# A change to a kernel

A Trainium2 kernel in raw Bass. Each change is traced through the code before it is run; then its result is given, and at the end why.

## The inputs

From the reference program:

~~~python
D_MODEL = 2048
BATCH = 1
SEQ = 256
DEPTH = 1
CHUNK = 64
Q_BLOCK = 128
FOX_HEADS = 8
FOX_HEAD_DIM = 128
DIFF_HEADS = 8
DIFF_QK_DIM = 64
DIFF_HEAD_DIM = 2 * DIFF_QK_DIM
ROPE_DIM = DIFF_QK_DIM // 4
ROPE_THETA = 500000.0
D_FF = 5504
CONV_WIDTH = 3
EPS = 1e-6
NEG_INF = -1e30
FOX_W = FOX_HEADS * FOX_HEAD_DIM
DIFF_W = DIFF_HEADS * DIFF_HEAD_DIM
MIX_W = FOX_W + DIFF_W
IN_COLS = 3 * FOX_W + FOX_HEADS + 3 * DIFF_W
kernel_name = "hybrid_fox_diffattn_convffn"
_drawn_inputs = setup_inputs
def setup_inputs(seed: int = 0) -> dict:
    key = jax.random.key(seed)
    ks = jax.random.split(key, 20)
    f32 = jnp.float32
    nrm = lambda k, shape, s: jax.random.normal(k, shape, f32) * s
    gain = lambda k, shape: 1.0 + 0.02 * jax.random.normal(k, shape, f32)
    return {
        "x": jax.random.normal(ks[0], (BATCH, SEQ, D_MODEL), f32),
        "norm1_g": gain(ks[1], (DEPTH, D_MODEL)),
        "w_in": nrm(ks[2], (DEPTH, D_MODEL, IN_COLS), D_MODEL ** -0.5),
        "b_forget": 3.0 + 0.5 * jax.random.normal(ks[3], (DEPTH, FOX_HEADS), f32),
        "fox_q_g": gain(ks[4], (DEPTH, FOX_HEAD_DIM)),
        "fox_k_g": gain(ks[5], (DEPTH, FOX_HEAD_DIM)),
        "diff_q_g": gain(ks[6], (DEPTH, DIFF_QK_DIM)),
        "diff_k_g": gain(ks[7], (DEPTH, DIFF_QK_DIM)),
        "lam_q1": nrm(ks[8], (DEPTH, DIFF_QK_DIM), 0.1),
        "lam_k1": nrm(ks[9], (DEPTH, DIFF_QK_DIM), 0.1),
        "lam_q2": nrm(ks[10], (DEPTH, DIFF_QK_DIM), 0.1),
        "lam_k2": nrm(ks[11], (DEPTH, DIFF_QK_DIM), 0.1),
        "diff_subln_g": gain(ks[12], (DEPTH, DIFF_HEAD_DIM)),
        "w_out": nrm(ks[13], (DEPTH, MIX_W, D_MODEL), MIX_W ** -0.5),
        "norm2_g": gain(ks[14], (DEPTH, D_MODEL)),
        "w_up": nrm(ks[15], (DEPTH, D_MODEL, 2 * D_FF), D_MODEL ** -0.5),
        "conv_w": nrm(ks[16], (DEPTH, CONV_WIDTH, 2 * D_FF), CONV_WIDTH ** -0.5),
        "conv_b": nrm(ks[17], (DEPTH, 2 * D_FF), 0.02),
        "w_down": nrm(ks[18], (DEPTH, D_FF, D_MODEL), D_FF ** -0.5),
    }
def setup_inputs(seed=0):
    import zlib
    import numpy as np
    out = dict(_drawn_inputs(seed))
    spreads = {}
    factors = {'norm1_g': 2.754,
     'fox_q_g': 8.0,
     'fox_k_g': 8.0,
     'diff_q_g': 4.749,
     'diff_k_g': 5.14,
     'lam_k1': 8.0,
     'lam_q2': 8.0,
     'diff_subln_g': 5.8,
     'norm2_g': 4.179,
     'conv_b': 4.385}
    for name, (base, spread) in spreads.items():
        noise = np.random.default_rng([zlib.crc32(name.encode()), seed]).standard_normal(out[name].shape)
        drawn = base * np.exp(spread * noise) if base else spread * noise
        out[name] = __import__('jax').numpy.asarray(drawn.astype(out[name].dtype))
    for name, factor in factors.items():
        out[name] = (out[name] * factor).astype(out[name].dtype)
    return out
~~~

## The kernel

This version passes the check below. Parts that the changes do not touch are left out, as marked.

~~~python
from contextlib import ExitStack
import numpy as np
import concourse.bass as bass
from concourse import mybir
F32 = mybir.dt.float32
F32R = mybir.dt.float32r
ALU = mybir.AluOpType
ACT = mybir.ActivationFunctionType
AX_X = mybir.AxisListType.X
P = 128
S, D, F = 256, 2048, 5504
H = 8
HD = 128
HEADS = 2 * H
M = S // P
KT = D // P
FT = F // P
QKV = 3 * HD
CHUNK, ROPE_HALF, DQK = 64, 8, 64
EPS = 1e-6
NEG = -1e30
LAMBDA_INIT = 0.2
RING = 4
# ... lines 24 to 30 stand in the diff
FULL = FT // BATCH
LAST = FT - FULL * BATCH
# ... lines 33 to 40 left out
BLOCK = 512
HALF = BLOCK // 2
OUT_BLOCKS = D // BLOCK
TILES = BLOCK // P
BLOCKS = [(m, blk) for blk in range(2) for m in range(M)]
SROW = P + S
TW = 8 * 4 * ROPE_HALF
C_TRIG, C_ID, C_DM, C_FM, C_END = np.cumsum([0, 8 * ROPE_HALF, P, SROW, SROW]).tolist()
# ... lines 49 to 52 left out
B_T, B_S, B_O = 4, 5, 7
UP_BANKS = [[0, 1, 2, 3], [4, 5, 6, 7]]
PAIR = [(h, b) for b in range(3) for h in (0, 1)] + [(0, 3)] + [(h, c - h) for c in range(4, 8) for h in (0, 1)] + [(1, 7)]
# ... lines 56 to 72 stand in the diff
        def sem(name):
            return ctx.enter_context(nc.semaphore(name))
        ps = ctx.enter_context(nc.psum_tensor("ps", [P, 8 * 512], F32))
        raw = sb("raw", RING * PW)
        w_hi = sb("w_hi", RING * PW, F32R)
        w_lo = sb("w_lo", RING * PW, F32R)
# ... lines 79 to 88 left out
        xs = sb("xs", KT * 2 * S, F32R, stack=up_in)
        with ExitStack() as att:
            def sa(name, cols, dt=F32, parts=P):
                return sb(name, cols, dt, parts, att)
            with ExitStack() as early:
                raw_ahead = sb("raw_ahead", AHEAD * W0, stack=early)
            mixed = sa("mixed", KT * 2 * S, F32R)
# ... lines 96 to 117 left out
            r1 = sa("r1", M)
# ... lines 119 to 123 left out
            sg = sa("sg", 1)
            with ExitStack() as early:
                xtok = sb("xtok", M * D, stack=early)
            cbc = sa("cbc", H * S)
            s_sb = sa("s_sb", 2 * SROW)
# ... lines 129 to 135 stand in the diff
        a_s = sb("a_s", RING * 2 * S, F32R, stack=hidden)
        ut, utT = [sb(n, M * 2 * UW, stack=hidden) for n in ("ut", "utT")]
# ... lines 138 to 148 left out
        w_first, hi_first, lo_first = sem("w_first"), sem("hi_first"), sem("lo_first")
        chunk_ready, fox_landed, fox_ready = sem("chunk_ready"), sem("fox_landed"), sem("fox_ready")
        r1_in, r1_ln, r1_guess, r1_sq, r1_half = [sem("r1_" + n) for n in ("in", "ln", "guess", "sq", "half")]
        rstd_in, rstd_ln, rstd_guess, rstd_sq = [sem("rstd_" + n) for n in ("in", "ln", "guess", "sq")]
        ors_in, ors_ln, ors_guess, ors_sq, ors_half = [sem("ors_" + n) for n in ("in", "ln", "guess", "sq", "half")]
        r2_in, r2_ln, r2_guess, r2_sq, r2_half = [sem("r2_" + n) for n in ("in", "ln", "guess", "sq", "half")]
        xhi_ready, xs_ready = sem("xhi_ready"), sem("xs_ready")
        xsum_done, xsum_added = sem("xsum_done"), sem("xsum_added")
        r1_ready, eps_ready = sem("r1_ready"), sem("eps_ready")
        hi_ready, split_done, piece_used = sem("hi_ready"), sem("split_done"), sem("piece_used")
# ... lines 159 to 163 left out
        p_turned, p_stored, p_landed, p_copied = sem("p_turned"), sem("p_stored"), sem("p_landed"), sem("p_copied")
        tp_done, qkT_ready, s_done = sem("tp_done"), sem("qkT_ready"), sem("s_done")
# ... lines 166 to 172 stand in the diff
        z_abs, z_ln = sem("z_abs"), sem("z_ln")
        head_bias, z_raw = sem("head_bias"), sem("z_raw")
# ... lines 175 to 182 left out
        def bank(b, lo=0, n=512):
            return ps[:, b * 512 + lo:b * 512 + lo + n]
        def f32(ap):
            return ap.bitcast(F32)
        def slot(t, s, n=PW, at=0):
            return t[:, s * PW + at:s * PW + at + n]
# ... lines 189 to 198 left out
        def tile(t, i, n=S, width=S, at=0):
            return t[:, bass.ds(i * width + at, n)]
        def weave(ap):
# ... lines 202 to 207 stand in the diff
            return ap.rearrange("p (j k) -> p k j", k=2)
        def down_bank(o, m, blk):
# ... lines 210 to 216 left out
        def x1_block(o, m, blk, at=0, n=BLOCK):
# ... lines 218 to 220 left out
        ident = const[:, C_ID:C_ID + P]
        block = ctx.enter_context(nc.Block())
        @block.sync
        def _(sp):
# ... lines 225 to 244 left out
            def in_pieces(i):
                for b in range(RING):
                    sp.wait_ge(split_done, i * RING + (b - RING + 1))
                    sp.dma_start(slot(raw, b, W1), win_d[bass.ds(i * (RING * P) + (b - 8) * P, P), :]
                                 ).then_inc(raw_landed[b], 16)
            def load_piece(g):
                sp.wait_ge(split_done, g - RING + 1)
                if g < IN_PIECES:
                    sp.dma_start(slot(raw, g % RING, W1), win_d[(g - 8) * P:(g - 7) * P, :]).then_inc(raw_landed[g % RING], 16)
# ... lines 254 to 256 left out
            def store_p(f):
                sp.wait_ge(p_turned, bounced(f))
                if f > P0:
                    sp.wait_ge(p_landed, 64 * bounced(f - 1))
                sp.dma_start(p_d, pdT[:]).then_inc(p_stored, 16)
            def read_p(f):
                sp.wait_ge(p_stored, 16 * bounced(f))
                if P0 < f <= H + 1:
                    sp.wait_ge(p_copied, bounced(f - 1))
                if f > H + 1:
                    sp.wait_ge(pv_done, f - 1)
# ... lines 268 to 273 stand in the diff
                    sp.wait_ge(xs_ready, KT)
                sp.dma_start(xT[:, c * PW:(c + 1) * PW], xtok_d[m][:, k * PW:(k + 1) * PW]).then_inc(x_again, 16)
            sp.dma_start(const[:, 0:C_EARLY], const_d[:, 0:C_EARLY]).then_inc(const_landed, 16)
            with sp.Fori(4, 2 * P0 + 2) as i:
                in_pieces(i)
            for f in range(P0, HEADS):
                for b in range(8):
# ... lines 281 to 289 stand in the diff
                        read_p(f)
# ... lines 291 to 301 left out
            def rest_pieces(first, stop, w):
                with sp.Fori(first // RING, stop // RING) as i:
                    for b in range(RING):
                        sp.wait_ge(split_done, i * RING + (b - RING + 1))
# ... lines 306 to 310 left out
            for g in range(ALL_PIECES // RING * RING, ALL_PIECES):
                sp.wait_ge(split_done, g - RING + 1)
# ... lines 313 to 326 left out
        def _(pe):
            def mm3_tokens(p, W, kt, s, k2):
                wh, wl = weave(slot(w_hi, s, W, k2 * W)), weave(slot(w_lo, s, W, k2 * W))
                for m in range(M):
                    o = bank(2 * p + m, 0, W)
                    xh = xs[:, kt * 2 * S + m * P:kt * 2 * S + (m + 1) * P]
                    xl = xs[:, kt * 2 * S + S + m * P:kt * 2 * S + S + (m + 1) * P]
# ... lines 334 to 346 left out
            def scores(f, kind):
                pe.wait_ge(qkT_ready, f)
                rows = [slice(0, P)] if kind == "fox" else [slice(c * DQK, (c + 1) * DQK) for c in range(2)]
                for qb in range(M):
                    for c, r in enumerate(rows):
                        w = (qb + 1) * P
                        last = pe.matmul(bank(B_S + c, qb * P, w), qkT[r, qb * P:(qb + 1) * P], qkT[r, S:S + w], start=True,
                                         stop=True, skip_group_check=True)
                last.then_inc(s_done, 1)
            def prob_transposes(f, kind):
                pe.wait_ge(p_ready, f)
                src = s_sb if kind == "fox" else pd
# ... lines 359 to 375 stand in the diff
                pe.matmul(bank(B_O, P, P), pT[:, P:S], v[0], start=False, stop=False, skip_group_check=True)
                pe.matmul(bank(B_O, P, P), pT[:, S:SROW], v[1], start=False, stop=True,
# ... lines 378 to 394 stand in the diff
                    last = pe.transpose(ps[0:H, B_T * 512 + m * P:B_T * 512 + (m + 1) * P],
                                        z[:, 5 * M * H + m * H:5 * M * H + (m + 1) * H], ident)
                last.then_inc(c_turned, 1)
            def attention_steps(f, p, kind, b, at):
                if b == at.get("turn"):
                    transposes(f, p, kind)
                if b == at["scores"]:
                    scores(f, kind)
# ... lines 403 to 409 stand in the diff
                    pe.wait_ge(evac_done, f * 4 - 4)
                for k2 in range(2):
                    last = mm3_tokens(par, QKV, 2 * b + k2, b % RING, k2)
                last.then_inc(piece_used, 1)
            def frame(f, par, kind, at=None, trail=False, forget=False, spill=False):
                for b in range(8):
                    projection(f, par, b)
                    if trail and b == TRAIL_AT["values"]:
# ... lines 418 to 425 stand in the diff
            pe.wait_ge(ones_set, 1)
# ... lines 427 to 438 stand in the diff
                last.then_inc(piece_used, 1)
            for b in range(8):
# ... lines 441 to 448 left out
                if b == 6:
                    pe.wait_ge(rowmax_done, 1)
                    scores(2, "diff")
                    prob_transposes(1, "diff")
                if b == 7:
# ... lines 454 to 472 stand in the diff
            frame(H + 2, 0, "fox", BLOCK_AT, spill=True)
            with pe.Fori(H // 2 + 1, H - 1) as i:
                frame(i * 2 + 1, 1, "fox", BLOCK_AT, spill=True)
                frame(i * 2 + 2, 0, "fox", BLOCK_AT, spill=True)
            frame(HEADS - 1, 1, "fox", BLOCK_AT, spill=True)
            def out_piece(blk, b):
                g = 8 * blk + b
                pe.wait_ge(split_done, OUT0 + g + 1)
                if b == 0 and blk < 2:
                    pe.wait_ge(evac_done, 4 * (HEADS - 1 + blk))
                for k2 in range(2):
                    kt = 2 * b + k2
                    if blk == 0 and kt >= KT - 2:
                        pe.wait_ge(mixlo_done, kt + 1)
                    wh, wl = [weave(slot(w, g % RING, BLOCK, k2 * BLOCK)) for w in (w_hi, w_lo)]
                    for m in range(M):
                        xh, xl = [tile(mixed, kt, P, 2 * S, m * S + h * P) for h in range(2)]
                        o = bank(2 * blk + m)
                        pe.matmul(o, xh, wh, start=(kt == 0), stop=False, skip_group_check=True)
                        pe.matmul(o, xh, wl, start=False, stop=False, skip_group_check=True)
                        last = pe.matmul(o, xl, wh, start=False, stop=(kt == KT - 1), skip_group_check=True)
# ... lines 494 to 504 stand in the diff
            def up_piece(nb, k, banks, w):
                pe.wait_ge(split_done, nb * KT + (UP0 + k + 1))
                for m in range(M):
                    xh, xl = [xs[:, k * 2 * S + m * S + h * P:k * 2 * S + m * S + (h + 1) * P] for h in range(2)]
                    for gv in range(2):
                        o = bank(banks[2 * m + gv], 0, w)
                        wh, wl = [weave(slot(t, k % RING, w, gv * w)) for t in (w_hi, w_lo)]
# ... lines 512 to 570 left out
        def _(act):
# ... lines 572 to 606 left out
            def move_qk(f, c):
# ... lines 608 to 610 left out
                src = qnT[32 * i:32 * (i + 1), :].rearrange("p (m n j t) -> p m n j t", m=M, n=2, j=4)[:, :, :, jj]
# ... lines 612 to 615 left out
            def exps(f, kind):
                act.wait_ge(negmax_done, f)
                for c in range(1 if kind == "fox" else 2):
                    for qb in range(2):
                        lo, n = c * SROW + qb * P, P * (1 + qb)
# ... lines 621 to 624 left out
            def copy_pT(f, unscaled=False):
                act.wait_ge(pt_done, pe_turned(f))
                if unscaled:
                    act.wait_ge(r1_ready, 1)
                    act.activation(pT[:, 0:S], bank(B_T, 0, S), ACT.Copy, scale=r1[:, 0:1])
# ... lines 630 to 647 stand in the diff
                    last = act.activation(osq[:, m * P:(m + 1) * P], bank(B_O, m * P, P), ACT.Square,
                                          accum_out=oss[:, m:m + 1])
                last.then_inc(osq_done, 1)
            def out_guess(f):
                guess_rsqrt(org[:], oms[:], ors_in, ors_ln, ors_guess, f)
            def attention_steps(f, kind, b, at):
                if b == at.get("turn"):
                    copy_qkT(f, kind)
                if b == at["scores"]:
                    exps(f, kind)
# ... lines 658 to 671 stand in the diff
                        act.activation(z[:, m * H:(m + 1) * H], z[:, m * H:(m + 1) * H], ACT.Copy,
                                       scale=r1[:, m:m + 1]).then_inc(z_evac, 1)
# ... lines 674 to 684 left out
            def frame(f, par, kind, next_kind, at=None, trail=False, last=False, forget=False, blocks=False, spill=False):
                for b in range(8):
                    if b == 7:
                        evacuate(f * 8 + 8, par, par)
                        if next_kind == "diff" or blocks:
                            head_norm(f + 1, next_kind)
# ... lines 691 to 696 stand in the diff
                        for c in range(*MOVES.get(b, (0, 0))):
                            move_qk(f, c)
                        if b == at["scores"]:
# ... lines 700 to 707 stand in the diff
                        forget_steps(b)
            def first_pair(g):
                h, b = PAIR[g]
                if g < HALVED:
                    half = (W1 if h else W0) // 2
                    for k in range(2):
# ... lines 714 to 719 left out
                        act.activation(slot(w_hi, g, half, k * half), slot(raw, g, half, k * half),
                                       ACT.Copy).then_inc(hi_ready if k else hi_first, 1)
# ... lines 722 to 728 left out
                act.activation(slot(w_hi, g % RING, w), first_raw(g, w), ACT.Copy).then_inc(hi_ready, 1)
# ... lines 730 to 747 left out
            for b in range(8):
                if b == 7:
                    exps(2, "diff")
# ... lines 751 to 761 left out
                    exps(1, "diff")
                    copy_qkT(2, "diff")
                if b == 6:
                    copy_pT(1, unscaled=True)
                if b == 7:
                    head_norm(3, "diff")
            for b in range(8):
# ... lines 769 to 790 stand in the diff
            frame(H + 1, 1, "fox", "fox", DIFF_AT, trail=True)
            frame(H + 2, 0, "fox", "fox", BLOCK_AT, blocks=True, spill=True)
            with act.Fori(H // 2 + 1, H - 1) as i:
                frame(i * 2 + 1, 1, "fox", "fox", BLOCK_AT, blocks=True, spill=True)
# ... lines 795 to 801 left out
            def move_x1(blk, c):
# ... lines 803 to 807 left out
                src = turned_block(blk)[32 * i:32 * (i + 1), :]
                src = src.rearrange("p (m n j t) -> p m n j t", m=M, n=TILES, j=4)[:, :, :, jj]
                dst = x1f[32 * jj:32 * (jj + 1), :].rearrange("p (n m t) -> p m n t", n=TILES, m=M)[:, :, :, 32 * i:32 * (i + 1)]
                act.activation(dst, src, ACT.Copy).then_inc(x1_moved, 1)
            def x1_hi(n):
                act.wait_ge(x1_moved, (n // TILES + 1) * 16)
                act.activation(part(tile(xs, n, 2 * S, 2 * S), 0), by_half(tile(x1f, n % TILES)), ACT.Copy,
                               scale=tile(vec, n, 1, 1, V_G2)).then_inc(x1hi_done, 1)
# ... lines 816 to 824 left out
            def out_split(g):
# ... lines 826 to 836 stand in the diff
                    x1_steps(blk - 1, b)
            def evacuate_up(pb, m, par, w):
                act.wait_ge(piece_used, pb * KT + (UP0 + KT))
                if not (isinstance(pb, int) and pb == 0):
                    act.wait_ge(u_turned, pb * 2)
                for gv in range(2):
                    at = (2 * m + gv) * w
                    act.activation(ut[:, at:at + w], bank(UP_BANKS[par][2 * m + gv], 0, w), ACT.Copy,
                                   scale=r2[:, m:m + 1]).then_inc(u_evac, 1)
            def move_up(pb, c, par, w):
# ... lines 847 to 853 left out
                src = utT[32 * i:32 * (i + 1), 0:2 * n * P].rearrange("p (m n j t) -> p m n j t", m=M, n=n, j=4)[:, :, :, jj]
                dst = uT[32 * jj:32 * (jj + 1), par * 2 * BATCH * UB:(par * 2 * BATCH + n) * UB].rearrange("p (n q) -> p n q", q=UB)
                dst = dst[:, :, 2:UB].rearrange("p n (m t) -> p m n t", m=M)[:, :, :, 32 * i:32 * (i + 1)]
                act.activation(dst, src, ACT.Copy).then_inc(u_moved, 1)
            def conv_tap2(pb, t, gate, par, tiles):
# ... lines 859 to 862 left out
                act.activation(conv_half(y2_t, t % 2, gate), pre_conv(par, t if gate else tiles + t, 2), ACT.Identity,
                               scale=tile(conv, i, 1, 8, off + 2), bias=tile(conv, i, 1, 8, off + 3)
# ... lines 865 to 946 left out
        def _(dve):
# ... lines 948 to 1027 left out
            def normalise(f, kind, first=False):
# ... lines 1029 to 1043 left out
                dve.scalar_tensor_tensor(out=rll[:], in0=lsum[:, 0:2], scalar=lams[:, 1:2], in1=rl[:, 2:4], op0=ALU.mult,
                                         op1=ALU.mult).then_inc(lrecip_done, 1)
                dve.wait_ge(lrecip_done, f)
                for qb in range(2):
                    lo, w = qb * P, P * (1 + qb)
# ... lines 1049 to 1052 left out
            def turn_p(f, kind):
                src = s_sb[:, 0:SROW] if kind == "fox" else pd[:]
                dve.wait_ge(p_ready, f)
                if not (isinstance(f, int) and f == P0):
                    dve.wait_ge(p_stored, f * 16 - 16 * P0)
                dve.transpose(pdT[:].rearrange("p (j s t) -> p j s t", j=4, s=3),
                              src.rearrange("p (s j t) -> p j s t", j=4, s=3)).then_inc(p_turned, 1)
            def out_stats(f):
                dve.wait_ge(osq_done, f)
                dve.scalar_tensor_tensor(out=oms[:], in0=oss[:], scalar=1.0 / HD, in1=tile(le, f % 2, M, M), op0=ALU.mult,
                                         op1=ALU.add).then_inc(ors_in, 1)
            def norm_o(f):
                newton(ors[:], oms[:], org[:], onm[:], ors_guess, f, ors_sq, ors_half, ors_done)
                dve.wait_ge(ors_done, f)
# ... lines 1067 to 1081 stand in the diff
                    dve.wait_ge(cbc_landed, 16)
                    dve.wait_ge(cq_landed, 16)
                for qb in range(2):
                    lo, w = qb * P, P * (1 + qb)
# ... lines 1086 to 1089 left out
                last.then_inc(head_bias, H + 1 if first else 1)
            def z_part(i):
                return z[:, i * M * H:(i + 1) * M * H]
            def before_split(f, kind, b, at, trail=False, p_blocks=False):
                if b == at["scores"]:
                    row_maxima(f, kind)
                if b == at["scores"] + 1:
# ... lines 1097 to 1113 stand in the diff
                                  None, ALU.mult)
                dve.scalar_tensor_tensor(out=qsc[:], in0=vec[:, V_DQ:V_DQ + 1], scalar=float(DQK) ** 0.5,
                                         in1=vec[:, V_DK:V_DK + 1], op0=ALU.mult, op1=ALU.mult).then_inc(gains_ready, 1)
                dve.tensor_scalar(sg[:], vec[:, V_SG:V_SG + 1], 1.0 - LAMBDA_INIT, None, ALU.mult)
# ... lines 1118 to 1122 left out
            def mean_square_x():
# ... lines 1124 to 1126 left out
                dve.tensor_scalar(rms_in[:], rms_in[:], 1.0 / D, EPS, ALU.mult, ALU.add).then_inc(r1_in, 1)
                dve.wait_ge(r1_in, 1)
                dve.tensor_scalar(eps_q[:], rms_in[:], DQK * EPS, None, ALU.mult).then_inc(eps_ready, 1)
            def rms_x():
                newton(r1[:], rms_in[:], r1g[:], nt1[:], r1_guess, 1, r1_sq, r1_half, r1_ready)
            def lam():
                dve.wait_ge(lam_exp, 1)
                dve.tensor_tensor(lams[:, 0:1], lams[:, 3:4], lams[:, 2:3], ALU.subtract).then_inc(par_step, 1)
# ... lines 1135 to 1144 left out
            def forget_log():
                dve.wait_ge(z_ln, 1)
                dve.tensor_tensor(z_part(5), z_part(4), z_part(0), ALU.subtract).then_inc(nlf_ready, 1)
# ... lines 1148 to 1158 left out
            def frame(f, p, kind, next_kind, at=None, trail=False, last=False, forget=False, turn=False, spill=False,
                      p_blocks=True):
                for b in range(8):
                    before_split(f, kind, b, at, trail, p_blocks)
                    if b == 7:
                        norm_stats(f + 1, next_kind)
                        if p_blocks and at is BLOCK_AT:
                            turn_p(f, kind)
                        norm_apply(f + 1, 1 - p, next_kind)
                    if forget and b == FORGET_AT["log"]:
                        forget_log()
# ... lines 1170 to 1175 stand in the diff
                    if forget:
                        forget_steps(b)
            def first_pair(g):
# ... lines 1179 to 1181 left out
                if g < HALVED:
                    half = (W1 if h else W0) // 2
                    for k in range(2):
                        if h == 0:
                            x_lo(2 * b + k)
                        dve.wait_ge(hi_ready if k else hi_first, g + 1)
                        dve.tensor_tensor(slot(w_lo, g, half, k * half), slot(raw, g, half, k * half),
                                          f32(slot(w_hi, g, half, k * half)),
                                          ALU.subtract).then_inc(split_done if k else lo_first, 1)
# ... lines 1191 to 1195 left out
                dve.wait_ge(hi_ready, g + 1)
                dve.tensor_tensor(slot(w_lo, g % RING, w), first_raw(g, w), f32(slot(w_hi, g % RING, w)),
                                  ALU.subtract).then_inc(split_done, 1)
# ... lines 1199 to 1214 left out
            for b in range(8):
                if b == 3:
                    row_maxima(1, "diff")
                if b == 5:
                    normalise(1, "diff", first=True)
                if b == 6:
                    dve.wait_ge(p_ready, 1)
                    row_maxima(2, "diff")
# ... lines 1223 to 1228 stand in the diff
                    norm_apply(2, 1, "diff")
                if b == 2:
                    lam()
                if b == 7:
# ... lines 1233 to 1247 stand in the diff
                if b == 0:
# ... lines 1249 to 1257 stand in the diff
            frame(H + 2, 1, "fox", "fox", BLOCK_AT, turn=True, spill=True)
# ... lines 1259 to 1265 stand in the diff
                    dve.wait_ge(x_again, 64)
                for m in range(M):
                    x1 = x1_block(0, m, blk)
                    dve.tensor_tensor(x1, bank(2 * blk + m), x1, ALU.add).then_inc(x1_done, 1)
# ... lines 1270 to 1275 left out
            def x1_lo(n):
                dve.wait_ge(x1hi_done, n + 1)
                xst = tile(xs, n, 2 * S, 2 * S)
                dve.scalar_tensor_tensor(out=part(xst, 1), in0=by_half(tile(x1f, n % TILES)), scalar=tile(vec, n, 1, 1, V_G2),
                                         in1=part(f32(xst), 0), op0=ALU.mult,
                                         op1=ALU.subtract).then_inc(h2_ready, 1)
# ... lines 1282 to 1287 left out
            def out_split(g):
                split_lo(OUT0 + g, g % RING)
# ... lines 1290 to 1296 stand in the diff
                for b in range(8):
# ... lines 1298 to 1307 left out
            def conv_taps(pb, t, gate, par, tiles):
# ... lines 1309 to 1311 left out
                dve.scalar_tensor_tensor(out=y1, in0=pre_conv(par, n, 1), scalar=tile(conv, i, 1, 8, c + 1),
                                         in1=y1, op0=ALU.mult, op1=ALU.add).then_inc(g_y1 if gate else v_y1, 1)
# ... lines 1314 to 1316 left out
                dve.scalar_tensor_tensor(out=y, in0=pre_conv(par, n, 0), scalar=tile(conv, i, 1, 8, c),
                                         in1=y1, op0=ALU.mult, op1=ALU.add).then_inc(g_y if gate else v_y, 1)
# ... lines 1319 to 1481 left out
    turn = 2 * ROPE_HALF
# ... lines 1483 to 1492 left out
    return dict(xT=f(xT), xtok=f(np.asarray(x)[0].reshape(M, P, D)), w0=f(head(0)), win=f(win), wrest=f(np.concatenate([wo, up, down])), const=f(const),
                row=f(row), vec=f(cw))
# ... lines 1495 to 1504 left out
~~~

## The check

Each version is built for the chip and then run in the instruction-level simulator with its race detector on. The run must end, and the outputs must be finite and agree with the reference within bounds. A version can fail by a data race, a semaphore race, a deadlock, NaN or inf, wrong values, a read of memory that it has not written, or a refusal by the build. The simulator fills memory that was never written with NaN and refuses most reads of bytes that still belong to an earlier tile.

## Change 1, to the kernel above

~~~diff
--- before.py
+++ after.py
@@ -24,7 +24,7 @@
 PW = 1024
 W0 = 2 * (QKV + H)
 W1 = 2 * QKV
-WARM_UP = 11
+WARM_UP = 7
 XW = 2 * S
 IN_PIECES = 8 * HEADS
 BATCH = 4
@@ -56,17 +56,19 @@
 X_BEFORE = (2, 4, 6, 7, 9, 11, 13)
 HALVED, AHEAD = 4, 8
 PAIR_END0 = PAIR.index((0, 7)) + 1
-P0, P_STOP = 4, HEADS - 1
+P0, P_STOP = 2, HEADS
 BLOCK_AT = dict(scores=5)
 MOVES = {1: (0, 5), 2: (5, 16)}
 DIFF_AT = dict(turn=2, scores=3)
-TRAIL_AT = dict(values=2, sums=2, norm=2, turn=4, hi=5, lo=6)
+TRAIL_AT = dict(copy=1, values=4, sums=4, stats=5, guess=6, norm=6, mix=5)
 CONV_TAIL = {11 + 3 * t: (FULL - 1, t, BATCH) for t in range(BATCH)} | {28 + 3 * t: (FULL, t, LAST) for t in range(LAST)}
 FORGET_AT = dict(scale=0, logits=0, exp=1, log=2, turn=3)
 OUT_AT = dict(turn=1, scores=2, probs=4, values=5)
+LAST_BLOCK_VALUES = 4
 def hybrid_layer_kernel(nc, xT_d, xtok_d, w0_d, win_d, wrest_d, const_d, row_d, vec_d, out_d):
     c_d = nc.dram_tensor("c_scratch", (H, S), F32, kind="Internal").ap()
     p_d = nc.dram_tensor("p_scratch", (P, SROW), F32, kind="Internal").ap()
+    o_d = nc.dram_tensor("o_scratch", (P, S), F32, kind="Internal").ap()
     with ExitStack() as ctx:
         def sb(name, cols, dt=F32, parts=P, stack=ctx):
             return stack.enter_context(nc.sbuf_tensor(name, [parts, cols], dt))
@@ -129,7 +131,7 @@
             pd, pdT, p_read = [sa(n, SROW) for n in ("pd", "pdT", "p_read")]
             pT = sa("pT", SROW)
             osq = sa("osq", S)
-            on = sa("on", S)
+            on, onT, o_read = [sa(n, S) for n in ("on", "onT", "o_read")]
             qkT = sa("qkT", 512)
             qnT = sa("qnT", 512)
         a_all = sb("a_all", FT * S, stack=hidden)
@@ -166,7 +168,8 @@
         rowmax_done, negmax_done, exp_done = sem("rowmax_done"), sem("negmax_done"), sem("exp_done")
         recip_done, lrecip_done, map2_done, p_ready = sem("recip_done"), sem("lrecip_done"), sem("map2_done"), sem("p_ready")
         pt_done, pT_ready, pv_done = sem("pt_done"), sem("pT_ready"), sem("pv_done")
-        osq_done, oturn_done, ors_done, onorm_done = sem("osq_done"), sem("oturn_done"), sem("ors_done"), sem("onorm_done")
+        osq_done, ors_done, onorm_done = sem("osq_done"), sem("ors_done"), sem("onorm_done")
+        o_turned, o_stored, o_landed = sem("o_turned"), sem("o_stored"), sem("o_landed")
         mixhi_done, mixlo_done = sem("mixhi_done"), sem("mixlo_done")
         par_step, lam_sums, lam_exp, lam_ready = sem("par_step"), sem("lam_sums"), sem("lam_exp"), sem("lam_ready")
         z_step, z_exp, nlf_ready, c_turned, c_ready = sem("z_step"), sem("z_exp"), sem("nlf_ready"), sem("c_turned"), sem("c_ready")
@@ -202,6 +205,10 @@
             return ap.rearrange("p (k q) -> p q k", k=2)
         def part(t, h):
             return t.rearrange("p (k h j) -> p h k j", k=2, h=2)[:, h]
+        def by_blocks(t, h):
+            return t.rearrange("p (k h i t) -> p h k i t", k=2, h=2, i=4)[:, h]
+        def landed_o():
+            return o_read[:].rearrange("p (i m t) -> p m i t", i=4, m=M)
         def by_half(ap):
             return ap.rearrange("p (k j) -> p k j", k=2)
         def by_parity(ap):
@@ -268,6 +275,18 @@
                 for j in range(4):
                     src = p_d[:, j * 3 * 32:(j + 1) * 3 * 32].rearrange("(i r) c -> r i c", i=4)
                     sp.dma_start(p_read[32 * j:32 * (j + 1), :].rearrange("r (i c) -> r i c", i=4), src).then_inc(p_landed, 16)
+            def store_o(f):
+                sp.wait_ge(o_turned, f)
+                if f > 1:
+                    sp.wait_ge(o_landed, 64 * (f - 1))
+                sp.dma_start(o_d, onT[:]).then_inc(o_stored, 16)
+            def read_o(f):
+                sp.wait_ge(o_stored, 16 * f)
+                if f > 1:
+                    sp.wait_ge(mixlo_done, f - 1)
+                for j in range(4):
+                    src = o_d[:, j * 64:(j + 1) * 64].rearrange("(i r) c -> r i c", i=4)
+                    sp.dma_start(o_read[32 * j:32 * (j + 1), :].rearrange("r (i c) -> r i c", i=4), src).then_inc(o_landed, 16)
             def load_x_again(c):
                 m, k = divmod(c, 2)
                 if c == 0:
@@ -281,9 +300,26 @@
                     load_piece(8 * (f + 1) + b)
                     if H + 2 <= f < H + 6 and b == 1:
                         load_x_again(f - (H + 2))
-                    if f <= H + 1 and b == 3:
+                    if f == 2 and b == 7:
+                        store_p(2)
+                    if f == 3:
+                        if b == 1:
+                            read_p(2)
+                        if b == 3:
+                            store_o(1)
+                        if b == 4:
+                            store_p(3)
+                        if b == 5:
+                            read_o(1)
+                        if b == 6:
+                            read_p(3)
+                    if 4 <= f <= H + 2 and b == 0:
+                        store_o(f - 2)
+                    if 4 <= f <= H + 2 and b == 2:
+                        read_o(f - 2)
+                    if 4 <= f <= H + 1 and b == 3:
                         store_p(f)
-                    if f <= H + 1 and b == 5:
+                    if 4 <= f <= H + 1 and b == 5:
                         read_p(f)
                     if H + 1 < f < P_STOP and b == 6:
                         store_p(f)
@@ -359,17 +395,17 @@
                 for i in range(3):
                     last = pe.transpose(bank(B_T, i * P, P), src[:, i * P:(i + 1) * P], ident)
                 last.then_inc(pt_done, 1)
-            def values(f, p, kind, first=False):
+            def values(f, p, kind, first=False, at=0):
                 if isinstance(f, int) and P0 <= f <= H:
                     pe.wait_ge(p_copied, bounced(f))
                 else:
                     pe.wait_ge(pT_ready, pe_turned(f))
-                if not first:
-                    pe.wait_ge(mixlo_done, f - 1)
+                if kind == "diff" and not first:
+                    pe.wait_ge(onorm_done, f - 1)
                 v = [qkv[:, (p * M + m) * QKV + 2 * HD:(p * M + m + 1) * QKV] for m in range(M)]
                 if kind == "fox":
-                    pe.matmul(bank(B_O, 0, S), v[0], pT[:, 0:S], start=True, stop=False, skip_group_check=True)
-                    pe.matmul(bank(B_O, P, P), v[1], pT[:, S:SROW], start=False, stop=True,
+                    pe.matmul(bank(B_O, at, S), v[0], pT[:, 0:S], start=True, stop=False, skip_group_check=True)
+                    pe.matmul(bank(B_O, at + P, P), v[1], pT[:, S:SROW], start=False, stop=True,
                               skip_group_check=True).then_inc(pv_done, 1)
                     return
                 pe.matmul(bank(B_O, 0, P), pT[:, 0:P], v[0], start=True, stop=True, skip_group_check=True)
@@ -378,17 +414,15 @@
                           skip_group_check=True).then_inc(pv_done, 1)
             def block_values(f, p):
                 pe.wait_ge(p_landed, f * 64 - 64 * (P0 - 1))
-                pe.wait_ge(mixlo_done, f - 1)
+                if isinstance(f, int) and f == H + 1:
+                    pe.wait_ge(onorm_done, H)
+                else:
+                    pe.wait_ge(mixlo_done, f - 1)
                 v = [qkv[:, (p * M + m) * QKV + 2 * HD:(p * M + m + 1) * QKV] for m in range(M)]
                 turned = p_read[:].rearrange("p (i s t) -> p s i t", i=4, s=3)
                 pe.matmul(bank(B_O, 0, S), v[0], turned[:, 0:2], start=True, stop=False, skip_group_check=True)
                 pe.matmul(bank(B_O, P, P), v[1], turned[:, 2], start=False, stop=True,
                           skip_group_check=True).then_inc(pv_done, 1)
-            def out_transposes(f):
-                pe.wait_ge(onorm_done, f)
-                for m in range(M):
-                    last = pe.transpose(bank(B_O, S + m * P, P), on[:, m * P:(m + 1) * P], ident)
-                last.then_inc(oturn_done, 1)
             def forget_turn():
                 pe.wait_ge(nlf_ready, 1)
                 for m in range(M):
@@ -403,7 +437,7 @@
                 if b == at.get("probs"):
                     prob_transposes(f, kind)
                 if b == at.get("values"):
-                    values(f, p, kind)
+                    values(f, p, kind, at=S)
             def projection(f, par, b):
                 pe.wait_ge(split_done, f * 8 + (b + 1))
                 if b == 0:
@@ -418,8 +452,6 @@
                         values(f - 1, par, "diff")
                     if spill and b == 5:
                         block_values(f - 1, par)
-                    if trail and b == TRAIL_AT["turn"]:
-                        out_transposes(f - 1)
                     attention_steps(f, 1 - par, kind, b, at)
                     if forget and b == FORGET_AT["turn"]:
                         forget_turn()
@@ -427,12 +459,27 @@
             scratch = bank(B_S + 1)
             for _ in range(WARM_UP):
                 pe.matmul(scratch, warm_r[:, 0:P], weave(warm_r[:]), start=True, stop=True, skip_group_check=True)
+            def high_parts_first(h, b, g, k2):
+                W, kt = QKV if h else QKV + H, 2 * b + k2
+                wh, wl = weave(slot(w_hi, g, W, k2 * W)), weave(slot(w_lo, g, W, k2 * W))
+                xh, xl = [[xs[:, kt * 2 * S + i * S + m * P:kt * 2 * S + i * S + (m + 1) * P] for m in range(M)] for i in range(2)]
+                pe.wait_ge(hi_ready if k2 else hi_first, g + 1)
+                pe.wait_ge(xhi_ready, kt + 1)
+                for m in range(M):
+                    pe.matmul(bank(2 * h + m, 0, W), xh[m], wh, start=(kt == 0), stop=False, skip_group_check=True)
+                pe.wait_ge(xs_ready, kt + 1)
+                for m in range(M):
+                    pe.matmul(bank(2 * h + m, 0, W), xl[m], wh, start=False, stop=False, skip_group_check=True)
+                pe.wait_ge(split_done if k2 else lo_first, g + 1)
+                for m in range(M):
+                    last = pe.matmul(bank(2 * h + m, 0, W), xh[m], wl, start=False, stop=False, skip_group_check=True)
+                return last
             for g, (h, b) in enumerate(PAIR):
                 for k2 in range(2):
-                    if g < HALVED and k2 == 0:
-                        pe.wait_ge(lo_first, g + 1)
-                    else:
-                        pe.wait_ge(split_done, g + 1)
+                    if g < HALVED:
+                        last = high_parts_first(h, b, g, k2)
+                        continue
+                    pe.wait_ge(split_done, g + 1)
                     if h == 0:
                         pe.wait_ge(xs_ready, 2 * b + k2 + 1)
                     last = mm3_tokens(h, QKV if h else QKV + H, 2 * b + k2, g % RING, k2)
@@ -454,19 +501,12 @@
                     values(1, 2, "diff", first=True)
             for b in range(8):
                 projection(3, 1, b)
-                if b == 0:
-                    prob_transposes(2, "diff")
                 if b == 3:
-                    out_transposes(1)
-                    pe.wait_ge(pT_ready, 2)
                     transposes(3, 0, "diff")
                 if b == 4:
+                    scores(3, "diff")
+                if b == 5:
                     values(2, 1, "diff")
-                    scores(3, "diff")
-                if b == 6:
-                    out_transposes(2)
-                if b == 7:
-                    prob_transposes(3, "diff")
             for f in range(4, H + 1):
                 frame(f, f % 2, "diff", DIFF_AT, trail=True, forget=f == 5)
             frame(H + 1, 1, "fox", DIFF_AT, trail=True)
@@ -494,11 +534,9 @@
                 last.then_inc(piece_used, 1)
             for b in range(8):
                 out_piece(0, b)
-                if b == 0:
-                    prob_transposes(HEADS - 1, "fox")
-                if b == 1:
-                    values(HEADS - 1, 0, "fox")
                 attention_steps(HEADS, 1, "fox", b, OUT_AT)
+                if b == LAST_BLOCK_VALUES:
+                    block_values(HEADS - 1, 0)
             for blk in range(1, OUT_BLOCKS):
                 for b in range(8):
                     out_piece(blk, b)
@@ -630,18 +668,23 @@
                     act.activation(pT[:, S:SROW], bank(B_T, S, P), ACT.Copy, scale=r1[:, 1:2]).then_inc(pT_ready, 1)
                     return
                 act.activation(pT[:], bank(B_T, 0, SROW), ACT.Copy).then_inc(pT_ready, 1)
-            def copy_p(f):
+            def copy_p(f, unscaled=False):
                 act.wait_ge(p_landed, 64 * bounced(f))
-                act.activation(pT[:].rearrange("p (s i t) -> p s i t", i=4, s=3),
-                               p_read[:].rearrange("p (i s t) -> p s i t", i=4, s=3), ACT.Copy).then_inc(p_copied, 1)
-            def mix_hi(f, kind):
-                act.wait_ge(pv_done if kind == "fox" else oturn_done, f)
+                to = pT[:].rearrange("p (s i t) -> p s i t", i=4, s=3)
+                landed = p_read[:].rearrange("p (i s t) -> p s i t", i=4, s=3)
+                if unscaled:
+                    act.activation(to[:, 0:2], landed[:, 0:2], ACT.Copy, scale=r1[:, 0:1])
+                    act.activation(to[:, 2], landed[:, 2], ACT.Copy, scale=r1[:, 1:2]).then_inc(p_copied, 1)
+                    return
+                act.activation(to, landed, ACT.Copy).then_inc(p_copied, 1)
+            def mix_hi(f, kind, at=0):
+                mxt = tile(mixed, f - 1, 2 * S, 2 * S)
                 if kind == "fox":
-                    src, scale = bank(B_O, 0, S), 1.0
-                else:
-                    src, scale = bank(B_O, S, S), sg[:]
-                act.activation(part(tile(mixed, f - 1, 2 * S, 2 * S), 0), by_half(src), ACT.Copy,
-                               scale=scale).then_inc(mixhi_done, 1)
+                    act.wait_ge(pv_done, f)
+                    act.activation(part(mxt, 0), by_half(bank(B_O, at, S)), ACT.Copy).then_inc(mixhi_done, 1)
+                    return
+                act.wait_ge(o_landed, 64 * f)
+                act.activation(by_blocks(mxt, 0), landed_o(), ACT.Copy, scale=sg[:]).then_inc(mixhi_done, 1)
             def out_sums(f):
                 act.wait_ge(pv_done, f)
                 for m in range(M):
@@ -658,14 +701,14 @@
                 if b == at.get("probs"):
                     copy_pT(f)
                 if b == at.get("values") and kind == "fox":
-                    mix_hi(f, kind)
+                    mix_hi(f, kind, S)
             def trailing_steps(f, b):
+                if b == TRAIL_AT["copy"]:
+                    copy_p(f - 1)
                 if b == TRAIL_AT["sums"]:
                     out_sums(f - 1)
-                if b == TRAIL_AT["norm"]:
+                if b == TRAIL_AT["guess"]:
                     out_guess(f - 1)
-                if b == TRAIL_AT["hi"]:
-                    mix_hi(f - 1, "diff")
             def forget_steps(b):
                 if b == FORGET_AT["scale"]:
                     for m in range(M):
@@ -691,6 +734,10 @@
                     split_next(f, b, PW if last and b >= 4 else W1)
                     if b == 7 and next_kind == "fox" and not blocks:
                         head_norm(f + 1, next_kind)
+                    if isinstance(f, int) and f == 4 and b == 1:
+                        mix_hi(1, "diff")
+                    if isinstance(f, int) and f <= H + 2 and b == TRAIL_AT["mix"]:
+                        mix_hi(f - 2, "diff")
                     if spill and b == 5:
                         mix_hi(f - 1, "fox")
                     if blocks:
@@ -700,8 +747,6 @@
                             exps(f, kind)
                     else:
                         attention_steps(f, kind, b, at)
-                    if trail and b == 0 and f > P0:
-                        copy_p(f - 1)
                     if trail:
                         trailing_steps(f, b)
                     if forget:
@@ -769,22 +814,20 @@
                 if b == 7:
                     evacuate(32, 1, 1)
                     head_norm(4, "diff")
-                    copy_pT(3)
                 split_next(3, b)
                 if b == 0:
                     out_sums(1)
                 if b == 1:
                     out_guess(1)
-                    copy_pT(2, unscaled=True)
                 if b == 3:
-                    mix_hi(1, "diff")
                     copy_qkT(3, "diff")
+                    copy_p(2, unscaled=True)
                 if b == 4:
-                    out_sums(2)
-                    out_guess(2)
                     exps(3, "diff")
                 if b == 5:
-                    mix_hi(2, "diff")
+                    out_sums(2)
+                if b == 6:
+                    out_guess(2)
             act.wait_ge(z_raw, 1)
             for f in range(4, H + 1):
                 frame(f, f % 2, "diff", "diff" if f < H else "fox", DIFF_AT, trail=True, forget=f == 5)
@@ -826,11 +869,9 @@
                 split_hi(OUT0 + g, g % RING, OUT0 // RING + 1 + g // RING)
             for b in range(8):
                 out_split(b + 4)
-                if b == 0:
-                    copy_pT(HEADS - 1)
-                if b == 1:
+                attention_steps(HEADS, "fox", b, OUT_AT)
+                if b == LAST_BLOCK_VALUES:
                     mix_hi(HEADS - 1, "fox")
-                attention_steps(HEADS, "fox", b, OUT_AT)
             for blk in range(1, OUT_BLOCKS):
                 for b in range(8):
                     out_split(8 * blk + b + 4)
@@ -1067,15 +1108,23 @@
                 for m in range(M):
                     last = dve.tensor_scalar(on[:, m * P:(m + 1) * P], bank(B_O, m * P, P), ors[:, m:m + 1], None, ALU.mult)
                 last.then_inc(onorm_done, 1)
-            def mix_lo(f, kind):
+            def turn_o(f):
+                dve.wait_ge(onorm_done, f)
+                if f > 1:
+                    dve.wait_ge(o_stored, 16 * (f - 1))
+                dve.transpose(onT[:].rearrange("p (j m t) -> p j m t", j=4, m=M),
+                              on[:].rearrange("p (m j t) -> p j m t", j=4, m=M)).then_inc(o_turned, 1)
+            def mix_lo(f, kind, at=0):
                 dve.wait_ge(mixhi_done, f)
                 mxt = tile(mixed, f - 1, 2 * S, 2 * S)
                 if kind == "fox":
-                    dve.tensor_tensor(part(mxt, 1), by_half(bank(B_O, 0, S)), part(f32(mxt), 0),
+                    dve.tensor_tensor(part(mxt, 1), by_half(bank(B_O, at, S)), part(f32(mxt), 0),
                                       ALU.subtract).then_inc(mixlo_done, 1)
                 else:
-                    dve.scalar_tensor_tensor(out=part(mxt, 1), in0=by_half(bank(B_O, S, S)), scalar=sg[:],
-                                             in1=part(f32(mxt), 0), op0=ALU.mult, op1=ALU.subtract).then_inc(mixlo_done, 1)
+                    for m in range(M):
+                        last = dve.scalar_tensor_tensor(out=by_blocks(mxt, 1)[:, m], in0=landed_o()[:, m], scalar=sg[:],
+                                                        in1=by_blocks(f32(mxt), 0)[:, m], op0=ALU.mult, op1=ALU.subtract)
+                    last.then_inc(mixlo_done, 1)
             def forget_bias(f):
                 first = isinstance(f, int) and f == H + 1
                 if first:
@@ -1097,17 +1146,16 @@
                     normalise(f, kind)
                     if p_blocks and at is not BLOCK_AT:
                         turn_p(f, kind)
-                if trail and b == TRAIL_AT["lo"]:
-                    mix_lo(f - 1, "diff")
             def after_split(f, kind, b, at, trail=False):
                 if kind == "fox" and b == 0:
                     forget_bias(f)
-                if trail and b == TRAIL_AT["sums"]:
+                if trail and b == TRAIL_AT["stats"]:
                     out_stats(f - 1)
                 if trail and b == TRAIL_AT["norm"]:
                     norm_o(f - 1)
+                    turn_o(f - 1)
                 if b == at.get("values") and kind == "fox":
-                    mix_lo(f, kind)
+                    mix_lo(f, kind, S)
             def parameters():
                 dve.wait_ge(row_landed, 16)
                 dve.tensor_scalar(row[:, R_BF - 4 * ROPE_HALF:R_BF], row[:, R_BF - 4 * ROPE_HALF:R_BF], float(DQK) ** 0.5,
@@ -1170,6 +1218,10 @@
                     split_next(f, b, PW if last and b >= 4 else W1)
                     if turn and b == 7:
                         turn_qk(f + 1, 1 - p)
+                    if isinstance(f, int) and f == 4 and b == 1:
+                        mix_lo(1, "diff")
+                    if isinstance(f, int) and f <= H + 2 and b == TRAIL_AT["mix"]:
+                        mix_lo(f - 2, "diff")
                     if spill and b == 5:
                         mix_lo(f - 1, "fox")
                     after_split(f, kind, b, at, trail)
@@ -1223,6 +1275,7 @@
                 if b == 7:
                     dve.wait_ge(pt_done, 1)
                     normalise(2, "diff")
+                    turn_p(2, "diff")
                     norm_stats(3, "diff")
                 split_next(2, b)
                 if b == 0:
@@ -1233,15 +1286,11 @@
                     norm_apply(3, 0, "diff")
             for b in range(8):
                 if b == 4:
-                    out_stats(2)
                     dve.wait_ge(p_ready, 2)
                     row_maxima(3, "diff")
-                    norm_o(2)
                 if b == 5:
-                    dve.wait_ge(pt_done, 2)
                     normalise(3, "diff")
-                if b == 6:
-                    mix_lo(2, "diff")
+                    turn_p(3, "diff")
                 if b == 7:
                     norm_stats(4, "diff")
                     norm_apply(4, 1, "diff")
@@ -1249,9 +1298,13 @@
                     out_stats(1)
                 if b == 1:
                     norm_o(1)
+                    turn_o(1)
                 split_next(3, b)
-                if b == 2:
-                    mix_lo(1, "diff")
+                if b == 5:
+                    out_stats(2)
+                if b == 6:
+                    norm_o(2)
+                    turn_o(2)
             for f in range(4, H + 1):
                 frame(f, 1 - f % 2, "diff", "diff" if f < H else "fox", DIFF_AT, trail=True, forget=f == 5)
             frame(H + 1, 0, "fox", "fox", DIFF_AT, trail=True, turn=True)
@@ -1259,7 +1312,7 @@
             with dve.Fori(H // 2 + 1, H - 1) as i:
                 frame(i * 2 + 1, 0, "fox", "fox", BLOCK_AT, turn=True, spill=True)
                 frame(i * 2 + 2, 1, "fox", "fox", BLOCK_AT, turn=True, spill=True)
-            frame(HEADS - 1, 0, "fox", "fox", BLOCK_AT, last=True, spill=True, p_blocks=False)
+            frame(HEADS - 1, 0, "fox", "fox", BLOCK_AT, last=True, spill=True)
             def x1_add(blk):
                 dve.wait_ge(piece_used, OUT0 + 8 * (blk + 1))
                 if blk == 0:
@@ -1290,7 +1343,7 @@
             for b in range(8):
                 before_split(HEADS, "fox", b, OUT_AT)
                 out_split(b + 4)
-                if b == 1:
+                if b == LAST_BLOCK_VALUES:
                     mix_lo(HEADS - 1, "fox")
                 after_split(HEADS, "fox", b, OUT_AT)
             for blk in range(1, OUT_BLOCKS):
~~~

### Trace

1. Hunks in order.
- Constants: WARM_UP 11→7, P0 4→2, P_STOP 15→16, new TRAIL_AT and LAST_BLOCK_VALUES=4.
- Memory: DRAM `o_d`, SBUF `onT` and `o_read` (256 fp32 each).
- Semaphores: `oturn_done` goes; `o_turned`, `o_stored`, `o_landed` come.
- Views: `by_blocks`, `landed_o`.
- SP: `store_o`/`read_o`, bounce schedule for heads 2 and 3.
- PE: `values` gets `at` and new waits; `block_values` waits differently at 9; `out_transposes` goes; `high_parts_first` comes; blocks 3 and OUT change.
- ACT: `copy_p(unscaled)`, `mix_hi` from `o_read`, new steps.
- DVE: `turn_o`, `mix_lo` per m, moved stats and norms, `turn_p` for heads 2, 3 and 15.

2. Load loop. `Fori(4, 2*P0+2)` now runs i=4,5, pieces 16..23. The next loop begins at f=2 with `load_piece(8*3+0)`=24. No gap, and the last f=15 still loads 128..135.

3. P counts. `turn_p(3)` waits `p_stored` 48-32=16, one store. `turn_p(15)` waits 240-32=208, 13 stores, heads 2..14. `block_values(15)` waits `p_landed` 15*64-64=896, 14 reads. The bodies of `bounced` and `pe_turned` are left out; f-P0+1 fits every printed use of the first.

4. Can SP block the engines? `store_p(3)` at f=3, b=4 needs `turn_p(3)`, DVE block 3, b=5. SP has by then loaded piece 36, and the ring offset puts DVE near piece 33. `read_p(3)` at b=6 needs `p_copied` 1, from `copy_p(2)` at ACT b=3, fed by `read_p(2)` at SP b=1. At f=15, b=6 the `store_p(f)` is followed by `read_p(f)`, which waits `pv_done` 14, produced in PE frame 15 at b=5. No cycle appears.

5. Reuse of `pT`. `copy_p(2)` overwrites head 1's data: `out_sums(1)` at ACT b=0 waited `pv_done` 1. `copy_p(3)` in frame 4 follows `out_sums(2)`, which waited `pv_done` 2. In frame f, `copy_p(f-1)` at b=1 follows `out_sums(f-2)` of frame f-1. The same waits protect `qkv` before the evacuation at b=7. Scales `r1[:,0:1]` on blocks 0,1 and `r1[:,1:2]` on block 2 match the key tiles of the old `copy_pT`.

6. Layout of the O bounce. The transpose gives onT[32i+r, 64j+32m+t] = on[32i+t, 128m+32j+r]. `read_o` puts it at o_read[32j+r, 64i+32m+t]: channel 32j+r, token 128m+32i+t. `landed_o` gives (m,i,t), and `by_blocks` writes column 256m+128h+32i+t. PE reads `m * S + h * P`, the same place, and `sg` is per channel. Values are right. Only the leading dimension steps partitions on the SBUF side of the DMA.

7. Reuse in the O bounce. `onT` waits `o_stored` 16(f-1); `o_d` waits `o_landed` 64(f-1); `o_read` waits `mixlo_done` f-1. Since each batch is consumed before the next, two batches do not share an intermediate count. First trip: `turn_o(1)` b=1, store b=3, read b=5, mix in frame 4 b=1. Middle: `read_o(5)` at f=7 waits `mixlo_done` 4, made in frame 6. Last: `turn_o(8)` in frame 9, store and read at SP f=10, mix at b=5 ahead of `mix_lo(9)`. Counts run 1..8, then 9.

8. PSUM for diff heads. B_O readers of head f are `out_sums` and `norm_o`; `onorm_done` f follows both through `osq_done`. `values(f+1)` waits it. `block_values(9)` waits `onorm_done` 8, and `mix_hi` for diff heads no longer reads PSUM. Closed. In block 3 the removed `pT_ready` 2 wait guarded `copy_pT(2)` on B_T, which is gone too; `values(1)` already waited `pT_ready` 1.

9. `le[f%2]`: `out_stats(2)` follows `normalise(3)`, which by parity uses the other half. Its writer is unprinted.

10. `high_parts_first`. Half 0 waits `hi_first`, half 1 `hi_ready`; then `xhi_ready`, `xs_ready`, and finally `lo_first` or `split_done`. `start` is on the first matmul of kt=0 in each of banks 0..3, so each bank is opened once. `last` reaches the `piece_used` increment. The three products match the old ones.

11. The OUT block. `block_values(15,0)` writes bank 7 columns 0..255 at b=4, and `values(16,1,at=S)` writes columns 256..511 at b=5. Columns are disjoint, and `mix_hi(16, S)` and `mix_lo(16, S)` read the right half. Does anything order the second write after the readers of the first? The old `pe.wait_ge(mixlo_done, f - 1)` is now absent for fox; the new guard reads `if kind == "diff" and not first`.

12. Following that. ACT at b=4 runs `attention_steps`, so `copy_pT(16)` raises `pT_ready`, and only then `mix_hi(15)`. PE at b=5 waits `split_done` OUT0+6, which DVE raised at its b=1 (`out_split(b + 4)` is ahead), and `pT_ready`, raised before `mix_hi(15)`. Neither covers `mix_hi(15)` on ACT or `mix_lo(15)` on DVE. The first wait for `mixlo_done` 15 is at kt=14, b=7, after `values(16)`. So PE may write bank 7, all partitions, while ACT or DVE reads it. ACT's `mix_hi(16)` can likewise overlap DVE's `mix_lo(15)`.

13. Does disjointness save it? By the Trainium skill's PSUM page, two engines on one bank and quadrant collide even at disjoint columns, and the rule is to guard by bank × quadrant. The twelve matmuls of `out_piece(0, 5)` usually separate them in time, but that is duration and not order. A detector that compares bytes, or only actual overlap, would stay silent.

14. Space: growth is 2 KiB per partition. The total cannot be formed from printed lines.

15. Weighing. Bounce counts, layout and reuse close. The one open fault is the unordered access to bank 7 between `values(16)` and `mix_hi(15)`/`mix_lo(15)`. The forecast is a PSUM bank conflict, with real doubt because the columns are disjoint and timing usually keeps them apart.

Verdict before the run: it fails with a data race (chance of passing: 46 in 100).

### Result

The version failed with a data race.

~~~text
PsumBankConflict: PSUM bank conflict (core 0): PE WRITE(ps) and the earlier Activation READ(ps) both use PSUM bank 7, partitions 0-31, and nothing orders them: the earlier instruction is Activation instruction #486 and engine PE is only synchronized with Activation instructions through #485.
Prior Instruction I-6601 : ACT Activation wait:S[pv_done]>=15 out=[dt.float32r@mixed_set+7168:[[8192, 128], [256, 2], [1, 128]]] in=[dt.float32@ps_set+3584:[[4096, 128], [1, 256]], 0, 1, 0] func=ActivationFunctionType.Copy  update:S[mixhi_done]++1
Current Instruction I-2595 :  PE Matmult wait:S[pT_ready]>=2 out=[dt.float32@ps_set+3840:[[4096, 128], [1, 256]]] in=[dt.float32@pT_set:[[384, 128], [1, 256]], dt.float32@qkv_set+1024:[[2304, 128], [1, 128]]] start_tensor_calc=True stop_tensor_calc=False tile_size=(128, 128) tile_position=(0, 0) 
~~~

## Trying a fix

Steps 11 and 12 found it: PE's write at `ps_set+3840`, waiting `pT_ready>=2`, is `values(16)`; Activation's read at 3584, waiting `pv_done>=15`, is `mix_hi(15)`, #486. PE knows only #485. The fox path needs its `mixlo_done` wait back, which covers both readers.

~~~diff
--- before.py
+++ after.py
@@ -401,5 +401,7 @@
                 else:
                     pe.wait_ge(pT_ready, pe_turned(f))
-                if kind == "diff" and not first:
+                if kind == "fox":
+                    pe.wait_ge(mixlo_done, f - 1)
+                elif not first:
                     pe.wait_ge(onorm_done, f - 1)
                 v = [qkv[:, (p * M + m) * QKV + 2 * HD:(p * M + m + 1) * QKV] for m in range(M)]
~~~

`mixlo_done` 15 follows `mix_lo(15)`, which waited `mixhi_done` 15, so both reads of bank 7 precede `values(16)`; `mix_hi(16)` then follows through `pv_done` 16. No cycle appears: `block_values(15)` is issued at b=4, before the new wait at b=5, and the split of piece 8 needs only pieces PE has already used. Diff heads keep their wait. What remains is a later fault that this one hid, perhaps in left-out lines. Chance of passing: 88 in 100.

The patched version passed the check.

The pass confirms that the restored fox wait orders bank 7 and ends in no deadlock; it was not run on a chip. The patch cures the fault. It gives up the overlap of head 16's values with head 15's mixing and keeps the rest of the change. A wait before the `values` call in `attention_steps` would serve as well. That splitting piece 8 needs only used pieces rests partly on the left-out body of `split_hi`.

## Why change 1 failed

The rule that decides the case, in the checker and on the Trainium skill's PSUM page, is that two engines may not use one bank and quadrant together, disjoint columns included. Before the change both heads used bank 7 as well, but the fox wait on `mixlo_done, f - 1` put head 16's write behind both readers of head 15.

On a chip. An overlap would raise `PSUM_COLLISION` and give wrong reads. The 12 matmuls of `out_piece(0, 5)` may often separate the two; how often is not run.

The trace in hindsight. Steps 11 and 12 decided it, and they hold. Step 13's doubt is settled: the checker objects to unordered use of one bank at disjoint columns. The message names only the PE and ACT pair; PE against `mix_lo(15)` follows from the same missing wait. Step 12's further pair, `mix_hi(16)` against `mix_lo(15)`, is likely but was not reported. The patched version orders it too: `mix_hi(16)` waits `pv_done` 16, which comes after PE's wait on `mixlo_done` 15. Steps 3 and 9 rest partly on left-out lines (`bounced`, `pe_turned`, the writer of `le`), as they say; step 14 could form no total.

To carry over. When a change drops a wait because two PSUM results now use disjoint columns, check whether they still share a bank and quadrant. If they do, find a wait, or a chain of waits, that puts the later write behind every read of the earlier result by another engine. A count raised earlier on a reader's queue does not cover its read.
